# A change to a kernel

A Trainium2 kernel in raw Bass. Each change is traced through the code before it is run; then its result is given, and at the end why.

## The inputs

From the reference program:

~~~python
D_MODEL = 1024
BATCH = 1
SEQ = 2048
DEPTH = 1
PLE_DIM = 256
HG_HEADS = 8
HG_KEY = 128
HG_VAL = 128
HG_KWIDTH = HG_HEADS * HG_KEY
HG_WIDTH = HG_HEADS * HG_VAL
HG_CHUNK = 64
S5_GROUP = 16
S5_WIDTH = 512
S5_GROUPS = S5_WIDTH // S5_GROUP
S5_STATE = 64
DT_MIN = 0.001
DT_MAX = 0.1
NORM_EPS = 1e-6
IN_SIZES = (HG_KWIDTH, HG_KWIDTH, HG_WIDTH, HG_WIDTH, S5_WIDTH, S5_WIDTH, D_MODEL, D_MODEL)
IN_COLS = HG_KWIDTH * 2 + HG_WIDTH * 2 + S5_WIDTH * 2 + D_MODEL * 2
kernel_name = "hybrid_hgrn2_s5_gated_block"
_drawn_inputs = setup_inputs
def setup_inputs(seed: int = 0) -> dict:
    key = jax.random.key(seed)
    ks = jax.random.split(key, 24)
    n = lambda k, shape, scale: jax.random.normal(k, shape, jnp.float32) * scale
    L, G, N, C = DEPTH, S5_GROUPS, S5_STATE, S5_GROUP
    a_im_base = jnp.pi * jnp.arange(N, dtype=jnp.float32)
    return {
        "x": n(ks[0], (BATCH, SEQ, D_MODEL), 1.0),
        "p": n(ks[1], (DEPTH, BATCH, SEQ, PLE_DIM), 1.0),
        "norm_g": 1.0 + n(ks[2], (L, D_MODEL), 0.02),
        "w_in": n(ks[3], (L, D_MODEL, IN_COLS), D_MODEL ** -0.5),
        "hg_lb": n(ks[4], (DEPTH + 1, HG_KWIDTH), 0.1),
        "hg_norm_g": 1.0 + n(ks[5], (L, HG_WIDTH), 0.02),
        "w_o_hg": n(ks[6], (L, HG_WIDTH, D_MODEL), HG_WIDTH ** -0.5),
        "s5_a_re": -0.5 + n(ks[7], (L, G, N), 0.01),
        "s5_a_im": a_im_base[None, None, :] + n(ks[8], (L, G, N), 0.01),
        "s5_log_dt": jax.random.uniform(ks[9], (L, G), jnp.float32, math.log(DT_MIN), math.log(DT_MAX)),
        "s5_b_re": n(ks[10], (L, G, N, C), (2.0 * C) ** -0.5),
        "s5_b_im": n(ks[11], (L, G, N, C), (2.0 * C) ** -0.5),
        "s5_c_re": n(ks[12], (L, G, C, N), N ** -0.5),
        "s5_c_im": n(ks[13], (L, G, C, N), N ** -0.5),
        "s5_d": n(ks[14], (L, G, C), 1.0),
        "w_glu": n(ks[15], (L, S5_WIDTH, 2 * S5_WIDTH), S5_WIDTH ** -0.5),
        "b_glu": n(ks[16], (L, 2 * S5_WIDTH), 0.01),
        "w_o_s5": n(ks[17], (L, S5_WIDTH, D_MODEL), S5_WIDTH ** -0.5),
        "w_out": n(ks[18], (L, D_MODEL, D_MODEL), D_MODEL ** -0.5),
        "ple_norm_g": 1.0 + n(ks[19], (L, D_MODEL), 0.02),
        "w_ple": n(ks[20], (L, PLE_DIM, D_MODEL), PLE_DIM ** -0.5),
        "w_ple_gate": n(ks[21], (L, D_MODEL, D_MODEL), D_MODEL ** -0.5),
        "final_norm_g": 1.0 + n(ks[22], (D_MODEL,), 0.02),
    }
def setup_inputs(seed=0):
    import zlib
    import numpy as np
    out = dict(_drawn_inputs(seed))
    spreads = {}
    factors = {'norm_g': 4.389,
     'hg_norm_g': 60.724,
     's5_a_re': 64.0,
     's5_a_im': 52.616,
     's5_log_dt': 53.472,
     's5_b_re': 64.0,
     's5_b_im': 64.0,
     's5_c_re': 64.0,
     's5_c_im': 64.0,
     'b_glu': 168.24,
     'ple_norm_g': 200.0,
     'final_norm_g': 22.472,
     'p': 3.542,
     'w_ple': 3.544,
     'w_ple_gate': 5.042}
    for name, (base, spread) in spreads.items():
        noise = np.random.default_rng([zlib.crc32(name.encode()), seed]).standard_normal(out[name].shape)
        drawn = base * np.exp(spread * noise) if base else spread * noise
        out[name] = __import__('jax').numpy.asarray(drawn.astype(out[name].dtype))
    for name, factor in factors.items():
        out[name] = (out[name] * factor).astype(out[name].dtype)
    return out
~~~

## The kernel

This version passes the check below. Parts that the changes do not touch are left out, as marked.

~~~python
from contextlib import ExitStack
import concourse.bass as bass
from concourse import mybir
F32 = mybir.dt.float32
F32R = mybir.dt.float32r
U32 = mybir.dt.uint32
ALU = mybir.AluOpType
ACT = mybir.ActivationFunctionType
ds = bass.ds
P = 128
SEQ = 2048
D = 1024
KT = D // P
TT = 512
NT = SEQ // TT
HEADS = 8
CH = 64
NCH = TT // CH
NPAIR = TT // P
EPS = 1e-6
S5W = 512
S5KT = S5W // P
# ... lines 23 to 25 left out
GC = 16
NS = 64
SC = 8
NCK = SEQ // SC
# ... lines 30 to 32 left out
QB, FB, IB, GB = 0, 8, 16, 24
UB, ZB, HB, SB = 32, 36, 40, 48
class Bufs:
    keep = None
    def __init__(self, nc, tag):
        self.nc, self.tag, self.stack, self.nums = nc, tag, ExitStack(), []
    def __enter__(self):
        self.stack.__enter__()
        return self
    def __exit__(self, *a):
        return self.stack.__exit__(*a)
    def sb(self, name, shape, dt=F32):
        return self.stack.enter_context(self.nc.sbuf_tensor(f"{self.tag}_{name}", shape, dt))
    def ps(self, name, shape=(P, TT)):
        return self.stack.enter_context(self.nc.psum_tensor(f"{self.tag}_{name}", list(shape), F32))
    def sem(self, name):
        s = self.stack.enter_context(self.nc.semaphore(f"{self.tag}_{name}"))
        self.nums.append(s.num)
        return s
    def pool_dma_sem(self, name):
        return self.keep.enter_context(self.nc.semaphore(f"{self.tag}_{name}"))
    def clear(self):
        nums = sorted(self.nums)
        starts = [n for n in nums if n - 1 not in nums]
        ends = [n for n in nums if n + 1 not in nums]
        for lo, hi in zip(starts, ends):
            self.nc.gpsimd.sem_clear(range(lo, hi + 1))
        self.nc.all_engine_barrier()
    def block(self):
        self.stack.callback(self.clear)
        return self.stack.enter_context(self.nc.Block())
def split_matmuls(pe, out, w_hi, w_lo, u_hi, u_lo, first, last):
    pe.matmul(out, w_hi, u_hi, start=first, stop=False)
    pe.matmul(out, w_hi, u_lo, start=False, stop=False)
    return pe.matmul(out, w_lo, u_hi, start=False, stop=last)
def prefetch(sp, c, blocks):
    for half, src in enumerate(blocks):
        dst = c["raw"][:, half]
        if len(src.shape) == 4:
            dst, src = dst.rearrange("p (b k) c -> p b k c", b=src.shape[0]), src.rearrange("b p k c -> p b k c")
        sp.dma_start(dst, src).then_inc(c["prefetched"][half], 16)
def prefetched(sp, c, number, raw_in):
# ... lines 75 to 206 stand in the diff
        qe = m.sb("qe", [P, NPAIR, 3, CH])
        ke = m.sb("ke", [P, NPAIR, 3, CH])
# ... lines 209 to 221 left out
        pf, pg, pi, pq = (m.ps(n) for n in ("pf", "pg", "pi", "pq"))
        pk, pv, psc, po = (m.ps(n) for n in ("pk", "pv", "psc", "po"))
        raw_in = [m.sem(f"raw_in{i}") for i in range(2)]
        w_hi_done, w_lo_done, proj_done = m.sem("w_hi"), m.sem("w_lo"), m.sem("proj")
        turned, kv_done, o_done, ms_done = (m.sem(n) for n in ("turned", "kv", "o", "ms"))
        sigf, sigg, iv_done, lf_done = (m.sem(n) for n in ("sigf", "sigg", "ivc", "lfd"))
        coef_done, e2_done, e1_done = m.sem("coefd"), m.sem("e2"), m.sem("e1")
        ivn_done, osq_done, ln_done, rstd_done = (m.sem(n) for n in ("ivn", "osqd", "ln", "rstdd"))
        ken_done, masked, states, sg_done = (m.sem(n) for n in ("kend", "masked", "states", "sgd"))
        lfin_done, scan_done, arg_done, d_done = (m.sem(n) for n in ("lfin", "scan", "arg", "d"))
        ke_done, qe_done, yn_done, y_done = (m.sem(n) for n in ("ked", "qed", "yn", "yd"))
        k_near_done, k_far_done, q_near_done, q_far_done = (m.sem(n) for n in ("knear", "kfar", "qnear", "qfar"))
# ... lines 234 to 240 stand in the diff
                head(h, False, False)
# ... lines 242 to 259 stand in the diff
                for t in range(NT - 1 if last else NT):
# ... lines 261 to 274 stand in the diff
                    ins = split_matmuls(pe, out[:], w_hi[:, kind, k], w_lo[:, kind, k], u_hi[:, k, at], u_lo[:, k, at],
                                        k == 0, k == KT - 1)
                ins.then_inc(proj_done, 1)
            def turn(s, first):
# ... lines 279 to 281 left out
                for p in range(NPAIR):
                    at = slice(p * P, (p + 1) * P)
                    pe.transpose(pk[:, at], ke[:, p, 1:3].rearrange("p a j -> p (a j)"), c["ident"][:]).then_inc(turned, 1)
                pe.wait_ge(iv_done, s + 1)
                for p in range(NPAIR):
                    at = slice(p * P, (p + 1) * P)
                    pe.transpose(pv[:, at], iv[:, at], c["ident"][:]).then_inc(turned, 1)
# ... lines 289 to 338 left out
            attend(STEPS - 1, False)
            mean_square(STEPS - 1)
# ... lines 341 to 347 stand in the diff
                act.activation(ivn[:].rearrange("p a n -> p (a n)"), pv[:], ACT.Copy).then_inc(ivn_done, 1)
            def scale_states(s, new_head):
                for p in range(1 if new_head else 0, NPAIR):
                    act.wait_ge(g_done, s * NPAIR + p)
                    act.activation(S[:, p], G[:, (p + 1) % 2], ACT.Copy, scale=coef[:, 2 * p:2 * p + 1]).then_inc(states, 1)
            def norm(s, first):
# ... lines 354 to 356 left out
                act.activation(osq[:], po[:], ACT.Square).then_inc(osq_done, 1)
                act.wait_ge(osq_done, s + 1)
                act.activation(osq_hi[:], osq[:], ACT.Copy).then_inc(osq_hi_done, 1)
                act.wait_ge(ms_done, s + 1)
                act.activation(osq[:], psc[:], ACT.Ln, scale=1.0 / P, bias=c["eps"][:]).then_inc(ln_done, 1)
                act.wait_ge(ln_done, s + 1)
                act.activation(osq[:], osq[:], ACT.Exp, scale=-0.5).then_inc(rstd_done, 1)
            def head(h, first, last):
                for t in range(NT):
# ... lines 366 to 384 left out
                    act.activation(lf[:], lf[:], ACT.Ln).then_inc(lf_done, 1)
# ... lines 386 to 388 left out
                    act.activation(coef[:], coef[:], ACT.Exp).then_inc(coef_done, 1)
                    act.wait_ge(d_done, n + 1)
                    act.activation(b[:], lf[:], ACT.Exp, scale=-1.0).then_inc(e2_done, 1)
                    act.activation(lf[:], lf[:], ACT.Exp).then_inc(e1_done, 1)
                    act.wait_ge(proj_done, n * 4 + 3)
                    act.activation(iv[:], pi[:], ACT.Copy).then_inc(iv_done, 1)
                    if split:
                        round_weights(h + 1, 2)
                    if recur:
                        norm(n - 1, first and t == 1)
# ... lines 399 to 406 stand in the diff
            norm(STEPS - 1, False)
        @block.vector
        def _(dve):
            mids = b[:].rearrange("p (n j) -> p n j", j=CH)[:, :, CH // 2 - 1:CH // 2]
            ends = b[:].rearrange("p (n j) -> p n j", j=CH)[:, :, CH - 1:CH]
            chunks = lambda x: x[:].rearrange("p (n j) -> p n j", j=CH)
            half = lambda x, i: x[:].rearrange("p (a b j) -> p a b j", b=2, j=CH)[:, :, i]
# ... lines 414 to 420 stand in the diff
                dve.wait_ge(turned, (s + 1) * 3 * NPAIR)
                dve.tensor_copy(ken[:].rearrange("p a n -> p (a n)"), pk[:]).then_inc(ken_done, 1)
                dve.copy_predicated(sT[:], c["causal"][:].rearrange("p (a n) -> p a n", a=1).to_broadcast([P, NPAIR, P]).bitcast(U32),
# ... lines 424 to 446 left out
                dve.scalar_tensor_tensor(y[:], po[:], c["hg_g"][:, ds(h, 1)], osq[:], ALU.mult, ALU.mult).then_inc(yn_done, 1)
                dve.wait_ge(yn_done, s + 1)
                dve.tensor_tensor(y[:], y[:], sg[:, t % 2], ALU.mult).then_inc(y_done, 1)
            def head(h, first, last):
                for t in range(NT):
# ... lines 452 to 457 left out
                    dve.tensor_scalar(lf[:], sig[:], c["omlb"][:, ds(h, 1)], c["lb"][:, ds(h, 1)], ALU.mult,
                                      ALU.add).then_inc(lfin_done, 1)
# ... lines 460 to 467 left out
                    dve.tensor_tensor_scan(b[:], c["restart"][:], lf[:], 0.0, ALU.mult, ALU.add).then_inc(scan_done, 1)
# ... lines 469 to 494 left out
                    dve.scalar_tensor_tensor(qe[:, :, 2], half(pq, 1), c["nomlb"][:, ds(h, 1)], half(lf, 1), ALU.mult, ALU.mult
                                             ).then_inc(q_near_done, 1)
                    dve.scalar_tensor_tensor(qe[:, :, 0], half(pq, 0), c["nomlb"][:, ds(h, 1)], half(lf, 0), ALU.mult, ALU.mult
                                             ).then_inc(qe_done, 1)
                    dve.wait_ge(q_near_done, n + 1)
                    dve.tensor_tensor(qe[:, :, 1], qe[:, :, 2], second, ALU.mult).then_inc(q_far_done, 1)
                    if recur:
# ... lines 502 to 510 stand in the diff
            turned_scores(STEPS - 1)
            carry_state(STEPS - 1, False, False)
# ... lines 513 to 521 stand in the diff
        w_lo = m.sb("w_lo", [P, 2, KT, P], F32R)
        stage = m.sb("stage", [P, NT, TT])
# ... lines 524 to 538 left out
        Z = m.sb("Z", [P, 2, SC + 1, GC])
# ... lines 540 to 549 left out
        ps = [m.ps(f"ps{t}") for t in range(NT)]
        py = [m.ps(f"py{q}") for q in range(2)]
        px, pin = m.ps("px"), m.ps("pin")
        raw_in = [m.sem(f"raw_in{i}") for i in range(2)]
        par_in, u_in = m.sem("par_in"), [m.sem(f"u_in{i}") for i in range(2)]
        w_hi_done, w_lo_done, proj_done = m.sem("w_hi_d"), m.sem("w_lo_d"), m.sem("proj")
        sig_done, staged, stored = m.sem("sig"), m.sem("staged"), m.pool_dma_sem("stored")
# ... lines 557 to 564 left out
        block = m.block()
        def slots(engine, body):
# ... lines 567 to 570 left out
            with engine.Fori(1, PAIRS // 2 - 1) as i:
                for r in range(2):
                    body(i * 2 + (Z_BLOCKS + r), i * 2 + r, r, False, False)
            for p in (PAIRS - 2, PAIRS - 1):
                body(Z_BLOCKS + p, p, p % 2, False, p == PAIRS - 1)
# ... lines 576 to 582 stand in the diff
                    sp.dma_start(U[:, r, q], src).then_inc(u_in[r], 16)
            def body(b, p, r, first, last):
                if not (last or (p is not None and isinstance(p, int) and p == PAIRS - 2)):
                    sp.wait_ge(w_lo_done, b + 1)
# ... lines 587 to 593 stand in the diff
                    if not first:
                        sp.wait_ge(y_done, p)
                    load_u(p + 1, 1 - r)
                sp.wait_ge(msb_done, p * 2 + 2)
                for j in range(SC):
# ... lines 599 to 605 stand in the diff
                             (dt[NS:P], a["s5_log_dt"][1:2].to_broadcast([NS, PAIRS]))):
                sp.dma_start(dst, src).then_inc(par_in, 16)
            slots(sp, body)
            sp.wait_ge(w_lo_done, NB)
            prefetch(sp, c, [a["w_glu"][0:2], a["w_glu"][2:4]])
            sp.wait_ge(gelu_done, PAIRS)
            for q in range(2):
                sp.dma_start(a["ys"][GRP - 2 + q].rearrange("c j n -> j c n"), ysb[:, 1, q]).then_inc(last_y_out, 16)
            sp.wait_ge(last_y_out, 32)
        @block.gpsimd
        def _(pool):
            pool.iota(nn[:], pattern=[[1, NCK]], base=0, channel_multiplier=0,
                      allow_small_or_imprecise_dtypes=True).then_inc(consts_done, 1)
            pool.iota(kk[:, 0:SC + 1], pattern=[[1, SC + 1]], base=0, channel_multiplier=0,
                      allow_small_or_imprecise_dtypes=True).then_inc(consts_done, 1)
            pool.iota(kk[:, SC + 1:NL], pattern=[[-1, SC]], base=SC - 1, channel_multiplier=0,
                      allow_small_or_imprecise_dtypes=True).then_inc(consts_done, 1)
            pool.memset(w_intra[:], 0.0).then_inc(zeroed, 1)
            pool.memset(Hp[:], 0.0).then_inc(zeroed, 1)
            pool.wait_ge(zeroed, 2)
            def store_y(p, r):
                pool.wait_ge(gelu_done, p + 1)
                for q in range(2):
                    dst = a["ys"][ds(p * 2 + q, 1)].rearrange("a c j n -> (a j) c n")
                    pool.dma_start(dst, ysb[:, r, q]).then_inc(ys_out[r], 16)
            def body(b, p, r, first, last):
                if p is not None and not first:
# ... lines 633 to 646 stand in the diff
                pool.wait_ge(ys_out[r], 16 * PAIRS - 32 * r)
        @block.tensor
        def _(pe):
            def project(b, r, t, first, ks=range(KT)):
                if not first and ks[0] == 0:
                    pe.wait_ge(staged, (b - 1) * NT + t + 1)
                at = slice(t * TT, (t + 1) * TT)
                for k in ks:
                    ins = split_matmuls(pe, ps[t][:], w_hi[:, r, k], w_lo[:, r, k], u_hi[:, k, at], u_lo[:, k, at],
                                        k == 0, k == KT - 1)
                if ks[-1] == KT - 1:
                    ins.then_inc(proj_done, 1)
            def body(b, p, r, first, last):
                pe.wait_ge(w_lo_done, b + 1)
# ... lines 661 to 702 left out
        def _(act):
# ... lines 704 to 707 left out
            def round_weights(b, r):
                act.wait_ge(raw_in[r], (b // 2) * 16 + 16 if isinstance(b, int) else b * 8 - r * 8 + 16)
                act.activation(w_hi[:, r], raw[:, r], ACT.Copy).then_inc(w_hi_done, 1)
            def gelu(p, r):
# ... lines 712 to 714 left out
                for q in range(2):
                    ins = act.activation(ysb[:, r, q], py[q][:, 0:NCK], ACT.Gelu_apprx_tanh)
                ins.then_inc(gelu_done, 1)
            def body(b, p, r, first, last):
                if p is not None:
# ... lines 720 to 722 left out
                    act.activation(trig[:], trig[:], ACT.Sin, scale=TWO_PI).then_inc(trig_done, 1)
                    act.wait_ge(mats_done, p + 1)
                    act.activation(w_in_t[:].rearrange("p k n -> p (k n)"), px[:, 0:2 * P], ACT.Copy).then_inc(turned_done, 1)
                for t in range(NT):
# ... lines 727 to 736 stand in the diff
                    if t == 0:
                        if not last:
                            round_weights(b + 1, 1 - r)
            round_weights(0, 0)
# ... lines 741 to 750 left out
        def _(dve):
# ... lines 752 to 846 left out
                        dve.scalar_tensor_tensor(msb[:, q, 0], c["ident"][0:GC, 0:GC], dd[:, q, pc], src[:, 0:GC],
                                                 ALU.mult, ALU.add).then_inc(msb_done, 1)
# ... lines 849 to 870 left out
            def body(b, p, r, first, last):
                if p is not None:
# ... lines 873 to 882 stand in the diff
                elif not last:
                    split_weights(b + 1, 1 - r)
                if p is not None:
# ... lines 886 to 894 left out
def phase_tail(nc, c, a):
    BANKS, XS = 6, 4
# ... lines 897 to 905 left out
    with Bufs(nc, "t") as m:
        two = lambda n, kt: [m.sb(f"{n}_{x}", [P, kt, TT], F32R) for x in ("hi", "lo")]
# ... lines 908 to 912 left out
        raw = c["raw"][:].rearrange("p a k c -> p a (k c)")
        w_hi = m.sb("w_hi", [P, 2, KT * P], F32R)
        w_lo = m.sb("w_lo", [P, 2, KT * P], F32R)
# ... lines 916 to 920 left out
        sq, sumsq = m.sb("sq", [P, TT]), m.sb("sumsq", [P, TT])
        rstd = m.sb("rstd", [P, 2, TT])
        ps = [m.ps(f"ps{i}") for i in range(BANKS)]
        ms = [m.ps(f"ms{i}") for i in range(2)]
        filled = [m.sem(f"filled{i}") for i in range(BANKS)]
        drained = [m.sem(f"drained{i}") for i in range(BANKS)]
        raw_in = [m.sem(f"raw_in{i}") for i in range(2)]
# ... lines 928 to 930 left out
        h_in, stored = m.pool_dma_sem("h_in"), m.pool_dma_sem("stored")
        last_stored = m.sem("last_stored")
        w_hi_done, w_lo_done = m.sem("w_hi_d"), m.sem("w_lo_d")
# ... lines 934 to 937 left out
        sq_done, summed = m.sem("sq_d"), m.sem("summed")
        ms_done, ln_done, rstd_done = m.sem("ms_d"), m.sem("ln_d"), m.sem("rstd_d")
        n_set, n_hi_done, n_lo_done, fin_done = m.sem("n_set"), m.sem("n_hi"), m.sem("n_lo"), m.sem("fin")
        block = m.block()
# ... lines 942 to 990 left out
        def _(sp):
            weights = dict(glu="w_glu", os5="w_o_s5", ple="w_ple", ohg="w_o_hg", out="w_out", pgate="w_ple_gate")
            def load_weights(sec, i, half):
                n = KT // KTS[sec]
                sp.dma_start(raw[:, half].rearrange("p (b k c) -> p b k c", b=n, c=P),
                             a[weights[sec]][i * n:(i + 1) * n].rearrange("b p k c -> p b k c")).then_inc(raw_in[half], 16)
# ... lines 997 to 1022 left out
            def unit(sec, t, body, u, i, first, last):
# ... lines 1024 to 1027 left out
                if nxt:
                    sp.wait_ge(w_lo_done, u + 1)
# ... lines 1030 to 1036 stand in the diff
                sp.wait_ge(fin_done, (NT - 1) * KT + k + 1)
                sp.dma_start(a["out"][k, :, (NT - 1) * TT:], h[:, k]).then_inc(last_stored, 16)
            sp.wait_ge(last_stored, 16 * KT)
        XPRO = [("y", k) for k in range(S5KT)] + [("o", k) for k in range(KT)]
        XBODY = [("p", k) for k in range(PLEKT)] + XPRO
# ... lines 1042 to 1044 left out
        def _(pool):
# ... lines 1046 to 1149 left out
            def round_weights(half, loads):
                act.wait_ge(raw_in[half], loads)
                act.activation(w_hi[:, half], raw[:, half], ACT.Copy).then_inc(w_hi_done, 1)
            def one_over_rms(which, t, preload=True):
                if preload:
                    act.preload_act_table_set("natural_log_exp_and_others")
                if which and not (isinstance(t, int) and t == 0):
                    act.wait_ge(fin_done, t * KT)
                act.wait_ge(ms_done, t * 2 + which + 1)
                act.activation(rstd[:, which], ms[which][:], ACT.Ln, scale=1.0 / D, bias=c["eps"][:]).then_inc(ln_done, 1)
                act.wait_ge(ln_done, t * 2 + which + 1)
                act.activation(rstd[:, which], rstd[:, which], ACT.Exp, scale=-0.5).then_inc(rstd_done, 1)
            def square(number, k):
                if not (isinstance(number, int) and number == 0):
                    act.wait_ge(summed, number)
                act.activation(sq[:], h[:, k], ACT.Square).then_inc(sq_done, 1)
# ... lines 1166 to 1258 left out
                dve.scalar_tensor_tensor(xn[:, k % 2], h[:, k], c["ple_g"][:, k:k + 1], rstd[:, 0], ALU.mult, ALU.mult
                                         ).then_inc(n_set, 1)
# ... lines 1261 to 1284 left out
                        dve.scalar_tensor_tensor(r[:, half], p_, c["b_glu"][:, i:i + 1], sgb[:, i % 2], ALU.add, ALU.mult
                                                 ).then_inc(drained[x.bank], 1)
# ... lines 1287 to 1339 left out
                dve.scalar_tensor_tensor(h[:, k], h[:, k], c["fin_g"][:, k:k + 1], rstd[:, 1], ALU.mult, ALU.mult
                                         ).then_inc(fin_done, 1)
# ... lines 1342 to 1348 left out
def build(nc, a):
    with ExitStack() as keep, Bufs(nc, "c") as m:
        Bufs.keep = keep
        c = dict(norm_g=m.sb("norm_g", [P, KT]), ple_g=m.sb("ple_g", [P, KT]), fin_g=m.sb("fin_g", [P, KT]),
                 hg_g=m.sb("hg_g", [P, HEADS]), b_glu=m.sb("b_glu", [P, KT]), lb=m.sb("lb", [P, HEADS]),
                 omlb=m.sb("omlb", [P, HEADS]), nomlb=m.sb("nomlb", [P, HEADS]), eps=m.sb("eps", [P, 1]),
                 ones=m.sb("ones", [P, P], F32R), ident=m.sb("ident", [P, P]), causal=m.sb("causal", [P, P]),
# ... lines 1356 to 1367 stand in the diff
               gates=(2 * KT, P, SEQ))
def columns(v):
# ... lines 1370 to 1384 left out
    half = glu.shape[0] // 2
    laid_out = dict(
        x=time_last(x[0]), p=time_last(p[0, 0]), norm_g=columns(norm_g[0]), w_in=weight_blocks(w_in[0]),
        hg_lb=hg_lb.reshape(2, HEADS, P).transpose(2, 0, 1), hg_norm_g=columns(hg_norm_g[0]), w_o_hg=weight_blocks(w_o_hg[0]),
# ... lines 1389 to 1406 left out
~~~

## The check

Each version is built for the chip and then run in the instruction-level simulator with its race detector on. The run must end, and the outputs must be finite and agree with the reference within bounds. A version can fail by a data race, a semaphore race, a deadlock, NaN or inf, wrong values, a read of memory that it has not written, or a refusal by the build. The simulator fills memory that was never written with NaN and refuses most reads of bytes that still belong to an earlier tile. The race detector takes semaphore waits and drains, with what follows from them, as order. Queue order serves between TensorE's matmuls and transposes, except in the row-tile case below; on another engine it does not order a compute instruction's write after an earlier compute instruction's read, whatever the distance. It also counts as data races, when nothing orders them, two engines on one PSUM bank and 32-partition quadrant, reads included; two matmuls from different row tiles of one tiling mode into one bank and quadrant; and two Pool instructions in which different Q7 cores both read or both write the same 16 partitions, the cores being counted from each operand's start partition. A wait on an engine's compute instruction covers its earlier compute instructions. Most reads of SBUF or PSUM bytes last written under another tensor's name are refused, padding included.

## Change 1, to the kernel above

~~~diff
--- before.py
+++ after.py
@@ -75,132 +75,22 @@
     for half in range(2):
         sp.wait_ge(c["prefetched"][half], 16 * number + 16)
         sp.sem_inc(raw_in[half], 16)
-def phase_norm_in(nc, c, a, u_hi, u_lo):
+def phase_head(nc, c, a, xs, u_hi, u_lo):
     FIRST = 4
-    with Bufs(nc, "n0") as m:
-        xs = c["xs"]
-        sq = m.sb("sq", [P, 2, TT])
-        rstd = m.sb("rstd", [P, 2, TT])
-        u = m.sb("u", [P, 4, TT])
-        lb2 = m.sb("lb2", [P, 2, HEADS])
-        lbm = m.sb("lbm", [P, HEADS])
-        lbs = m.sb("lbs", [P, HEADS])
-        ms = m.ps("ms", (P, NT, TT))
-        first_in, x_in = [m.sem(f"first_in{i}") for i in range(FIRST)], [m.sem(f"x_in{i}") for i in range(1, NT)]
-        small_in = m.sem("small_in")
-        sq_done, ms_done, ln_done, rstd_done = (m.sem(n) for n in ("sq", "ms", "ln", "rstd"))
-        u_done, hi_done, lo_done = (m.sem(n) for n in ("u", "hi", "lo"))
-        ones_done, lb_done, lbe_done = m.sem("ones"), m.sem("lb"), m.sem("lbe")
-        mk = m.sem("masks")
-        block = m.block()
-        @block.sync
-        def _(sp):
-            for i in range(FIRST):
-                ks = slice(i * KT // FIRST, (i + 1) * KT // FIRST)
-                sp.dma_start(xs[:, ks, 0:TT], a["x"][:, ks, 0:TT]).then_inc(first_in[i], 16)
-            for dst, src in ((c["norm_g"][:], a["norm_g"]), (c["ple_g"][:], a["ple_norm_g"]),
-                             (c["fin_g"][:], a["final_norm_g"]), (c["hg_g"][:], a["hg_norm_g"]),
-                             (c["b_glu"][:], a["b_glu"]), (lb2[:], a["hg_lb"])):
-                sp.dma_start(dst, src).then_inc(small_in, 16)
-            for t in range(1, NT):
-                sp.dma_start(xs[:, :, t * TT:(t + 1) * TT], a["x"][:, :, t * TT:(t + 1) * TT]).then_inc(x_in[t - 1], 16)
-            prefetch(sp, c, [a["w_in"][FB], a["w_in"][GB]])
-        @block.gpsimd
-        def _(pool):
-            pool.memset(c["ones"][:].bitcast(F32), 1.0).then_inc(ones_done, 1)
-            pool.memset(c["ident"][:], 0.0).then_inc(mk, 1)
-            pool.memset(c["causal"][:], 1.0).then_inc(mk, 1)
-            pool.memset(c["restart"][:], 1.0).then_inc(mk, 1)
-            pool.wait_ge(mk, 3)
-            pool.affine_select(out=c["ident"][:], in_=c["ident"][:], compare_op=ALU.not_equal, fill=1.0,
-                               base=0, pattern=[[-1, P]], channel_multiplier=1).then_inc(mk, 1)
-            pool.affine_select(out=c["causal"][:], in_=c["causal"][:], compare_op=ALU.is_ge, fill=0.0,
-                               base=0, pattern=[[1, P]], channel_multiplier=-1).then_inc(mk, 1)
-            pool.memset(c["restart"][:].rearrange("p (n j) -> p n j", j=CH)[:, :, 0:1], 0.0).then_inc(mk, 1)
-        @block.tensor
-        def _(pe):
-            pe.wait_ge(ones_done, 1)
-            for n in range(NT * KT):
-                t, k = n // KT, n % KT
-                pe.wait_ge(sq_done, n + 1)
-                pe.matmul(ms[:, t], c["ones"][:].bitcast(F32), sq[:, n % 2], start=k == 0, stop=k == KT - 1).then_inc(ms_done, 1)
-        @block.scalar
-        def _(act):
-            def square(n):
-                t, k = n // KT, n % KT
-                if t == 0 and k % (KT // FIRST) == 0:
-                    act.wait_ge(first_in[k // (KT // FIRST)], 16)
-                elif k == 0:
-                    act.wait_ge(x_in[t - 1], 16)
-                if n >= 2:
-                    act.wait_ge(ms_done, n - 1)
-                act.activation(sq[:, n % 2], xs[:, k, t * TT:(t + 1) * TT], ACT.Square).then_inc(sq_done, 1)
-            def one_over_rms(t):
-                act.wait_ge(ms_done, KT * (t + 1))
-                if t >= 2:
-                    act.wait_ge(u_done, KT * (t - 1))
-                act.activation(rstd[:, t % 2], ms[:, t], ACT.Ln, scale=1.0 / D, bias=c["eps"][:]).then_inc(ln_done, 1)
-                act.wait_ge(ln_done, t + 1)
-                act.activation(rstd[:, t % 2], rstd[:, t % 2], ACT.Exp, scale=-0.5).then_inc(rstd_done, 1)
-            for k in range(KT):
-                square(k)
-            act.preload_act_table_set("natural_log_exp_and_others")
-            act.wait_ge(lb_done, 1)
-            one_over_rms(0)
-            act.wait_ge(lb_done, 3)
-            act.activation(lb2[:], lb2[:], ACT.Exp).then_inc(lbe_done, 1)
-            for t in range(NT):
-                for k in range(KT):
-                    n = t * KT + k
-                    act.wait_ge(u_done, n + 1)
-                    act.activation(u_hi[:, k, t * TT:(t + 1) * TT], u[:, n % 4], ACT.Copy).then_inc(hi_done, 1)
-                    if t + 1 < NT and k < KT // 2:
-                        square(t * KT + KT + 2 * k)
-                        square(t * KT + KT + 2 * k + 1)
-                    if t + 1 < NT and k == KT - 2:
-                        one_over_rms(t + 1)
-        @block.vector
-        def _(dve):
-            def split_lo(n):
-                t, k = n // KT, n % KT
-                dve.wait_ge(hi_done, n + 1)
-                at = slice(t * TT, (t + 1) * TT)
-                dve.tensor_tensor(u_lo[:, k, at], u[:, n % 4], u_hi[:, k, at].bitcast(F32), ALU.subtract).then_inc(lo_done, 1)
-            dve.memset(c["eps"][:], EPS).then_inc(lb_done, 1)
-            dve.wait_ge(small_in, 16 * 6)
-            dve.tensor_tensor(lbm[:], lb2[:, 0], lb2[:, 1], ALU.max).then_inc(lb_done, 1)
-            dve.wait_ge(lb_done, 2)
-            dve.tensor_tensor(lb2[:], lb2[:], lbm[:].rearrange("p (a h) -> p a h", a=1).to_broadcast([P, 2, HEADS]),
-                              ALU.subtract).then_inc(lb_done, 1)
-            for t in range(NT):
-                dve.wait_ge(rstd_done, t + 1)
-                for k in range(KT):
-                    n = t * KT + k
-                    if n >= 4:
-                        dve.wait_ge(lo_done, n - 3)
-                    dve.scalar_tensor_tensor(u[:, n % 4], xs[:, k, t * TT:(t + 1) * TT], c["norm_g"][:, k:k + 1], rstd[:, t % 2],
-                                             ALU.mult, ALU.mult).then_inc(u_done, 1)
-                    if n >= 2:
-                        split_lo(n - 2)
-                if t == 0:
-                    dve.wait_ge(lbe_done, 1)
-                    dve.tensor_tensor(lbs[:], lb2[:, 0], lb2[:, 1], ALU.add).then_inc(lb_done, 1)
-                    dve.wait_ge(lb_done, 4)
-                    dve.reciprocal(lbs[:], lbs[:]).then_inc(lb_done, 1)
-                    dve.wait_ge(lb_done, 5)
-                    dve.tensor_tensor(c["lb"][:], lb2[:, 0], lbs[:], ALU.mult).then_inc(lb_done, 1)
-                    dve.wait_ge(lb_done, 6)
-                    dve.tensor_scalar(c["omlb"][:], c["lb"][:], -1.0, 1.0, ALU.mult, ALU.add).then_inc(lb_done, 1)
-                    dve.tensor_scalar(c["nomlb"][:], c["lb"][:], 1.0, None, ALU.subtract).then_inc(lb_done, 1)
-            split_lo(NT * KT - 2)
-            split_lo(NT * KT - 1)
-def phase_hgrn(nc, c, a, u_hi, u_lo):
     STEPS = HEADS * NT
     KIND = [FB, GB, IB, QB]
+    NW = NCK // NT
     with Bufs(nc, "hg") as m:
         raw = c["raw"]
         w_hi = m.sb("w_hi", [P, 4, KT, P], F32R)
         w_lo = m.sb("w_lo", [P, 4, KT, P], F32R)
+        with Bufs(nc, "n0") as first_bufs:
+            raw_b = first_bufs.sb("raw_b", [P, 2, KT, P])
+            stage = first_bufs.sb("stage", [P, S5KT, TT])
+            sq = first_bufs.sb("sq", [P, 4, TT])
+            sumsq = first_bufs.sb("sumsq", [P, 2, TT])
+            rstd = first_bufs.sb("rstd", [P, 2, TT])
+            lb2, lbm, lbs = (first_bufs.sb(n, [P, k, HEADS]) for n, k in (("lb2", 2), ("lbm", 1), ("lbs", 1)))
         sig = m.sb("sig", [P, TT])
         lf = m.sb("lf", [P, TT])
         b = m.sb("b", [P, TT])
@@ -234,7 +124,16 @@
         r_done, g_done, psc_zeroed, span_done = (m.sem(n) for n in ("r", "g", "psc_zeroed", "span_d"))
         osq_hi_done, osq_lo_done = m.sem("osq_hi_d"), m.sem("osq_lo_d")
         zeroed, o_out, last_out = m.sem("zeroed"), m.pool_dma_sem("o_out"), m.sem("last_out")
+        first_in, x_in = [m.sem(f"first_in{i}") for i in range(FIRST)], [m.sem(f"x_in{i}") for i in range(1, NT)]
+        raw_b_in, small_in = [m.sem(f"raw_b_in{i}") for i in range(2)], m.sem("small_in")
+        u_stored = [m.sem(f"u_stored{i}") for i in range(S5KT)]
+        w_hi_b_done, w_lo_b_done = m.sem("w_hi_b"), m.sem("w_lo_b")
+        sq_done, added, xms_done, xln_done, xrstd_done = (m.sem(n) for n in ("sq", "added", "xms", "xln", "xrstd"))
+        u_done, hi_done, lo_done = (m.sem(n) for n in ("u", "hi", "lo"))
+        u_filled, u_staged = m.sem("u_filled"), m.sem("u_staged")
+        ones_done, lb_done, lbe_done, mk = m.sem("ones"), m.sem("lb"), m.sem("lbe"), m.sem("masks")
         block = m.block()
+        tile_of = lambda t: slice(t * TT, (t + 1) * TT)
         def heads(engine, head):
             head(0, True, False)
             with engine.Fori(1, HEADS - 1) as h:
@@ -242,18 +141,42 @@
             head(HEADS - 1, False, True)
         @block.sync
         def _(sp):
+            def load_weights(h, kind):
+                sp.wait_ge(w_lo_done, h * 4 + kind + 1)
+                sp.dma_start(raw[:, kind % 2], a["w_in"][ds(h + KIND[kind], 1)].rearrange("a p k c -> (a p) k c")
+                             ).then_inc(raw_in[kind % 2], 16)
             def head(h, first, last):
                 for kind in range(2 if first else 0, 4):
-                    sp.wait_ge(w_lo_done, h * 4 + kind - 1)
-                    sp.dma_start(raw[:, kind % 2], a["w_in"][ds(h + KIND[kind], 1)].rearrange("a p k c -> (a p) k c")
-                                 ).then_inc(raw_in[kind % 2], 16)
-            prefetched(sp, c, 0, raw_in)
+                    load_weights(h, kind)
+            def store_u(t, b):
+                sp.wait_ge(u_staged, t * S5KT + b + 1)
+                dst = a["us"].rearrange("(k g) c j n -> k (g c) j n", k=S5KT)[b, :, :, t * NW:(t + 1) * NW]
+                sp.dma_start(dst, stage[:, b].rearrange("p (j n) -> p j n", j=SC)).then_inc(u_stored[b], 16)
+            for i in range(FIRST):
+                ks = slice(i * KT // FIRST, (i + 1) * KT // FIRST)
+                sp.dma_start(xs[:, ks, 0:TT], a["x"][:, ks, 0:TT]).then_inc(first_in[i], 16)
+            for i in range(2):
+                sp.dma_start(raw[:, i], a["w_in"][UB + i]).then_inc(raw_in[i], 16)
+            for dst, src in ((c["norm_g"][:], a["norm_g"]), (lb2[:], a["hg_lb"]), (c["hg_g"][:], a["hg_norm_g"])):
+                sp.dma_start(dst, src).then_inc(small_in, 16)
+            for i in range(2):
+                sp.dma_start(raw_b[:, i], a["w_in"][UB + 2 + i]).then_inc(raw_b_in[i], 16)
+            for t in range(1, NT):
+                sp.dma_start(xs[:, :, tile_of(t)], a["x"][:, :, tile_of(t)]).then_inc(x_in[t - 1], 16)
+            for dst, src in ((c["ple_g"][:], a["ple_norm_g"]), (c["fin_g"][:], a["final_norm_g"]), (c["b_glu"][:], a["b_glu"])):
+                sp.dma_start(dst, src).then_inc(small_in, 16)
+            for t in range(NT):
+                for b in range(S5KT):
+                    if t == NT - 1 and b < 2:
+                        load_weights(0, b)
+                    store_u(t, b)
             heads(sp, head)
-            sp.wait_ge(w_lo_done, HEADS * 4)
-            prefetch(sp, c, [a["w_in"][UB], a["w_in"][UB + 1]])
+            sp.wait_ge(w_lo_done, HEADS * 4 + 2)
+            prefetch(sp, c, [a["w_in"][ZB], a["w_in"][ZB + 1]])
             sp.wait_ge(y_done, STEPS)
             sp.dma_start(a["o_gated"][HEADS - 1, :, (NT - 1) * TT:], y[:]).then_inc(last_out, 16)
             sp.wait_ge(last_out, 16)
+            sp.wait_ge(small_in, 16 * 6)
         @block.gpsimd
         def _(pool):
             def head(h, first, last):
@@ -261,14 +184,64 @@
                     pool.wait_ge(y_done, h * NT + t + 1)
                     pool.dma_start(a["o_gated"][ds(h, 1), :, t * TT:(t + 1) * TT].rearrange("a p n -> (a p) n"),
                                    y[:]).then_inc(o_out, 16)
+            pool.memset(c["ones"][:].bitcast(F32), 1.0).then_inc(ones_done, 1)
+            pool.memset(c["ident"][:], 0.0).then_inc(mk, 1)
+            pool.memset(c["causal"][:], 1.0).then_inc(mk, 1)
+            pool.memset(c["restart"][:], 1.0).then_inc(mk, 1)
+            pool.wait_ge(mk, 3)
+            pool.affine_select(out=c["ident"][:], in_=c["ident"][:], compare_op=ALU.not_equal, fill=1.0,
+                               base=0, pattern=[[-1, P]], channel_multiplier=1).then_inc(mk, 1)
+            pool.affine_select(out=c["causal"][:], in_=c["causal"][:], compare_op=ALU.is_ge, fill=0.0,
+                               base=0, pattern=[[1, P]], channel_multiplier=-1).then_inc(mk, 1)
+            pool.memset(c["restart"][:].rearrange("p (n j) -> p n j", j=CH)[:, :, 0:1], 0.0).then_inc(mk, 1)
+            for i in range(2):
+                pool.wait_ge(w_hi_b_done, i + 1)
+                pool.tensor_tensor(w_lo[:, 2 + i], raw_b[:, i], w_hi[:, 2 + i].bitcast(F32), ALU.subtract).then_inc(w_lo_b_done, 1)
+            for t in range(1, NT):
+                for k in range(1, KT):
+                    pool.wait_ge(sq_done, t * KT + k + 1)
+                    if k == 1 and t >= 3:
+                        pool.wait_ge(xms_done, KT + t - 2)
+                    elif k > 1:
+                        pool.wait_ge(added, (t - 1) * (KT - 1) + k - 1)
+                    before = sq[:, 0] if k == 1 else sumsq[:, t % 2]
+                    pool.tensor_tensor(sumsq[:, t % 2], before, sq[:, k % 4], ALU.add).then_inc(added, 1)
+            pool.wait_ge(sigf, 1)
             pool.memset(sT[:], 0.0).then_inc(zeroed, 1)
             heads(pool, head)
             pool.wait_ge(o_out, 16 * STEPS - 16)
         @block.tensor
         def _(pe):
+            def normed_blocks(t):
+                for half in range(2):
+                    pair = (2 * half, 2 * half + 1)
+                    if t == 0:
+                        pe.wait_ge((w_lo_done, w_lo_b_done)[half], 2)
+                    else:
+                        pe.wait_ge(u_staged, (t - 1) * S5KT + pair[1] + 1)
+                    for k in range(KT):
+                        if half == 0:
+                            pe.wait_ge(lo_done, t * KT + k + 1)
+                        elif k == 3 and t + 1 < NT:
+                            pe.wait_ge(added, (t + 1) * (KT - 1))
+                            pe.matmul((pk, pv)[(t + 1) % 2][:], c["ones"][:].bitcast(F32), sumsq[:, (t + 1) % 2],
+                                      start=True, stop=True).then_inc(xms_done, 1)
+                        for b in pair:
+                            ins = split_matmuls(pe, (pf, pg, pi, pq)[b][:], w_hi[:, b, k], w_lo[:, b, k],
+                                                u_hi[:, k, tile_of(t)], u_lo[:, k, tile_of(t)], k == 0, k == KT - 1)
+                            if k == KT - 1:
+                                ins.then_inc(u_filled, 1)
+            pe.wait_ge(ones_done, 1)
+            for k in range(KT):
+                pe.wait_ge(sq_done, k + 1)
+                pe.matmul(pk[:], c["ones"][:].bitcast(F32), sq[:, k % 4], start=k == 0, stop=k == KT - 1).then_inc(xms_done, 1)
+            for t in range(NT):
+                normed_blocks(t)
             def project(n, t, kind, new_weights):
                 if new_weights:
-                    pe.wait_ge(w_lo_done, n + kind + 1)
+                    pe.wait_ge(w_lo_done, n + kind + 3)
+                if isinstance(n, int) and n == 0:
+                    pe.wait_ge(u_staged, (NT - 1) * S5KT + kind + 1)
                 out = (pf, pg, pi, pq)[kind]
                 at = slice(t * TT, (t + 1) * TT)
                 for k in range(KT):
@@ -341,7 +314,7 @@
         @block.scalar
         def _(act):
             def round_weights(h, kind):
-                act.wait_ge(raw_in[kind % 2], (h * 2 + kind // 2 + 1) * 16)
+                act.wait_ge(raw_in[kind % 2], (h * 2 + kind // 2 + 2) * 16)
                 act.activation(w_hi[:, kind], raw[:, kind % 2], ACT.Copy).then_inc(w_hi_done, 1)
             def turned_iv(s):
                 act.wait_ge(turned, s * 3 * NPAIR + 2 * NPAIR)
@@ -399,8 +372,75 @@
                     if split:
                         act.wait_ge(proj_done, n * 4 + 4)
                         round_weights(h + 1, 3)
-            for kind in range(4):
+            def square(t, k):
+                if t == 0:
+                    act.wait_ge(first_in[k // (KT // FIRST)], 16)
+                    if k >= 4:
+                        act.wait_ge(xms_done, k - 3)
+                else:
+                    act.wait_ge(x_in[t - 1], 16)
+                    if k >= 4:
+                        act.wait_ge(added, (t - 1) * (KT - 1) + max(k - 4, 1))
+                    elif t >= 2:
+                        act.wait_ge(added, (t - 2) * (KT - 1) + k + 4)
+                act.activation(sq[:, k % 4], xs[:, k, tile_of(t)], ACT.Square).then_inc(sq_done, 1)
+            def one_over_rms(t):
+                act.wait_ge(xms_done, KT + t)
+                if t >= 2:
+                    act.wait_ge(u_done, KT * (t - 1))
+                act.activation(rstd[:, t % 2], (pk, pv)[t % 2][:], ACT.Ln, scale=1.0 / D, bias=c["eps"][:]).then_inc(xln_done, 1)
+                act.wait_ge(xln_done, t + 1)
+                act.activation(rstd[:, t % 2], rstd[:, t % 2], ACT.Exp, scale=-0.5).then_inc(xrstd_done, 1)
+            def round_u(t, k):
+                act.wait_ge(u_done, t * KT + k + 1)
+                act.activation(u_hi[:, k, tile_of(t)], xs[:, k, tile_of(t)], ACT.Copy).then_inc(hi_done, 1)
+            def drain(t, b):
+                act.wait_ge(u_filled, t * S5KT + b + 1)
+                if t >= 1:
+                    act.wait_ge(u_stored[b], t * 16)
+                act.activation(stage[:, b].rearrange("p (j n) -> p j n", j=SC),
+                               (pf, pg, pi, pq)[b][:].rearrange("p (n j) -> p j n", j=SC), ACT.Copy).then_inc(u_staged, 1)
+            act.preload_act_table_set("natural_log_exp_and_others")
+            for k in range(KT):
+                square(0, k)
+            act.wait_ge(lb_done, 1)
+            one_over_rms(0)
+            for k in range(KT):
+                if k < 2:
+                    act.wait_ge(raw_in[k], 16)
+                    act.activation(w_hi[:, k], raw[:, k], ACT.Copy).then_inc(w_hi_done, 1)
+                round_u(0, k)
+                if 2 <= k < 4:
+                    act.wait_ge(raw_b_in[k - 2], 16)
+                    act.activation(w_hi[:, k], raw_b[:, k - 2], ACT.Copy).then_inc(w_hi_b_done, 1)
+                elif k >= 4:
+                    square(1, k - 4)
+            for k in range(4, KT):
+                square(1, k)
+            drain(0, 0)
+            drain(0, 1)
+            act.wait_ge(lb_done, 3)
+            act.activation(lb2[:], lb2[:], ACT.Exp).then_inc(lbe_done, 1)
+            one_over_rms(1)
+            for t in range(1, NT):
+                for k in range(KT):
+                    round_u(t, k)
+                    if t + 1 < NT:
+                        square(t + 1, k)
+                    if k == 2:
+                        drain(t - 1, 2)
+                        drain(t - 1, 3)
+                for kind in range(2):
+                    drain(t, kind)
+                    if t == NT - 1:
+                        round_weights(0, kind)
+                if t + 1 < NT:
+                    one_over_rms(t + 1)
+            for kind in range(2, 4):
+                drain(NT - 1, kind)
                 round_weights(0, kind)
+            for sem in u_stored:
+                act.wait_ge(sem, NT * 16)
             heads(act, head)
             turned_iv(STEPS - 1)
             scale_states(STEPS - 1, False)
@@ -414,7 +454,7 @@
             second = coef[:].rearrange("p (a b) -> p a b", b=2)[:, :, 1:2].to_broadcast([P, NPAIR, CH])
             col = lambda x: x.rearrange("p (n a) -> p n a", a=1)
             def split_weights(h, kind):
-                dve.wait_ge(w_hi_done, h * 4 + kind + 1)
+                dve.wait_ge(w_hi_done, h * 4 + kind + 3)
                 dve.tensor_tensor(w_lo[:, kind], raw[:, kind % 2], w_hi[:, kind].bitcast(F32),
                                   ALU.subtract).then_inc(w_lo_done, 1)
             def turned_scores(s):
@@ -502,9 +542,44 @@
                         gate(n - 1, h - 1 if t == 0 else h, (t - 1) % NT)
                     if split:
                         split_weights(h + 1, 3)
+            def normalise(t, k):
+                dve.scalar_tensor_tensor(xs[:, k, tile_of(t)], xs[:, k, tile_of(t)], c["norm_g"][:, k:k + 1], rstd[:, t % 2],
+                                         ALU.mult, ALU.mult).then_inc(u_done, 1)
+            def split_u(t, k):
+                dve.wait_ge(hi_done, t * KT + k + 1)
+                dve.tensor_tensor(u_lo[:, k, tile_of(t)], xs[:, k, tile_of(t)], u_hi[:, k, tile_of(t)].bitcast(F32),
+                                  ALU.subtract).then_inc(lo_done, 1)
+            def lower_bounds():
+                dve.tensor_tensor(lbm[:, 0], lb2[:, 0], lb2[:, 1], ALU.max).then_inc(lb_done, 1)
+                dve.wait_ge(lb_done, 2)
+                dve.tensor_tensor(lb2[:], lb2[:], lbm[:].to_broadcast([P, 2, HEADS]), ALU.subtract).then_inc(lb_done, 1)
+                dve.wait_ge(lbe_done, 1)
+                dve.tensor_tensor(lbs[:, 0], lb2[:, 0], lb2[:, 1], ALU.add).then_inc(lb_done, 1)
+                dve.wait_ge(lb_done, 4)
+                dve.reciprocal(lbs[:, 0], lbs[:, 0]).then_inc(lb_done, 1)
+                dve.wait_ge(lb_done, 5)
+                dve.tensor_tensor(c["lb"][:], lb2[:, 0], lbs[:, 0], ALU.mult).then_inc(lb_done, 1)
+                dve.wait_ge(lb_done, 6)
+                dve.tensor_scalar(c["omlb"][:], c["lb"][:], -1.0, 1.0, ALU.mult, ALU.add).then_inc(lb_done, 1)
+                dve.tensor_scalar(c["nomlb"][:], c["lb"][:], 1.0, None, ALU.subtract).then_inc(lb_done, 1)
+            dve.memset(c["eps"][:], EPS).then_inc(lb_done, 1)
             dve.memset(psc[:], 0.0).then_inc(psc_zeroed, 1)
+            dve.wait_ge(small_in, 16 * 3)
+            for t in range(NT):
+                dve.wait_ge(xrstd_done, t + 1)
+                for k in range(KT):
+                    normalise(t, k)
+                    if t == 0 and k < 2:
+                        dve.wait_ge(w_hi_done, k + 1)
+                        dve.tensor_tensor(w_lo[:, k], raw[:, k], w_hi[:, k].bitcast(F32), ALU.subtract).then_inc(w_lo_done, 1)
+                    if k >= 1:
+                        split_u(t, k - 1)
+                split_u(t, KT - 1)
+                if t == 0:
+                    lower_bounds()
             for kind in range(4):
                 split_weights(0, kind)
+            dve.wait_ge(sigf, 1)
             dve.memset(R[:], 0.0).then_inc(r_done, 1)
             dve.wait_ge(zeroed, 1)
             heads(dve, head)
@@ -513,9 +588,8 @@
             split_square(STEPS - 1)
             gate(STEPS - 1, HEADS - 1, NT - 1)
 def phase_s5(nc, c, a, u_hi, u_lo):
-    NB, U_BLOCKS, Z_BLOCKS = 24, S5KT, 2 * S5KT
+    NB, Z_BLOCKS = 20, S5KT
     NL = 2 * SC + 1
-    NW = NCK // NT
     with Bufs(nc, "s5") as m:
         raw = c["raw"]
         w_hi = m.sb("w_hi", [P, 2, KT, P], F32R)
@@ -576,7 +650,7 @@
         @block.sync
         def _(sp):
             def load_weights(b, r):
-                sp.dma_start(raw[:, r], a["w_in"][ds(b + UB, 1)].rearrange("a p k c -> (a p) k c")).then_inc(raw_in[r], 16)
+                sp.dma_start(raw[:, r], a["w_in"][ds(b + ZB, 1)].rearrange("a p k c -> (a p) k c")).then_inc(raw_in[r], 16)
             def load_u(p, r):
                 for q in range(2):
                     src = a["us"][ds(p * 2 + q, 1)].rearrange("a c j n -> (a j) c n")
@@ -587,7 +661,6 @@
                     load_weights(b + 2, r)
                 if p is None:
                     if b == Z_BLOCKS - 1:
-                        sp.wait_ge(stored, 16 * NT * U_BLOCKS)
                         load_u(0, 0)
                     return
                 if not last:
@@ -599,7 +672,7 @@
                     rows = slice(j * GC, (j + 1) * GC)
                     sp.dma_start(w_intra[rows, r, :, j * GC:P], msb[:, :, 0:SC - j].rearrange("c q j d -> c q (j d)")
                                  ).then_inc(intra_in, 16)
-            prefetched(sp, c, 1, raw_in)
+            prefetched(sp, c, 0, raw_in)
             for dst, src in ((are[:], a["s5_a_re"]), (aim[:], a["s5_a_im"]), (bre[:], a["s5_b_re"]), (bim[:], a["s5_b_im"]),
                              (cre[:], a["s5_c_re"]), (cim[:], a["s5_c_im"]), (dd[:], a["s5_d"]),
                              (dt[0:NS], a["s5_log_dt"][0:1].to_broadcast([NS, PAIRS])),
@@ -633,14 +706,9 @@
                     store_y(p - 1, 1 - r)
                 for t in range(NT):
                     pool.wait_ge(staged, b * NT + t + 1)
-                    if p is None and b < U_BLOCKS:
-                        dst = a["us"].rearrange("(k g) c j n -> k (g c) j n", k=S5KT)[b, :, :, t * NW:(t + 1) * NW]
-                        src = stage[:, t].rearrange("p (j n) -> p j n", j=SC)
-                    else:
-                        out = a["silu_z"][b - U_BLOCKS:b - U_BLOCKS + 1] if p is None else a["gates"][ds(p, 1)]
-                        dst = out[:, :, t * TT:(t + 1) * TT].rearrange("a p n -> (a p) n")
-                        src = stage[:, t]
-                    pool.dma_start(dst, src).then_inc(stored, 16)
+                    out = a["silu_z"][b:b + 1] if p is None else a["gates"][ds(p, 1)]
+                    dst = out[:, :, t * TT:(t + 1) * TT].rearrange("a p n -> (a p) n")
+                    pool.dma_start(dst, stage[:, t]).then_inc(stored, 16)
                     pool.wait_ge(stored, (b * NT + t) * 16 + 16)
             slots(pool, body)
             for r in range(2):
@@ -727,10 +795,7 @@
                     act.wait_ge(proj_done, b * NT + t + 1)
                     if not (p is None and b == 0):
                         act.wait_ge(stored, ((b - 1) * NT + t) * 16 + 16)
-                    if p is None and b < U_BLOCKS:
-                        act.activation(stage[:, t].rearrange("p (j n) -> p j n", j=SC),
-                                       ps[t][:].rearrange("p (n j) -> p j n", j=SC), ACT.Copy).then_inc(staged, 1)
-                    elif p is None:
+                    if p is None:
                         act.activation(stage[:, t], ps[t][:], ACT.Sigmoid).then_inc(sig_done, 1)
                     else:
                         act.activation(stage[:, t], ps[t][:], ACT.Sigmoid).then_inc(staged, 1)
@@ -873,10 +938,10 @@
                     matrices, angles, taps, states = pair(p, r, first)
                     matrices()
                     angles()
-                if p is None and b >= U_BLOCKS:
+                if p is None:
                     for t in range(NT):
                         e = b * NT + t
-                        dve.wait_ge(sig_done, e - U_BLOCKS * NT + 1)
+                        dve.wait_ge(sig_done, e + 1)
                         dve.tensor_tensor(stage[:, t], ps[t][:], stage[:, t], ALU.mult).then_inc(staged, 1)
                         if t == 0:
                             split_weights(b + 1, 1 - r)
@@ -1030,7 +1095,7 @@
                     load_weights(nxt[0], nxt[1], parity(sec, body, t, i))
             for k in range(S5KT):
                 sp.dma_start(xa[:, k], y_source(k, 0)).then_inc(first_xa_in[k], 16)
-            prefetched(sp, c, 2, raw_in)
+            prefetched(sp, c, 1, raw_in)
             load_ein("glu", 0, 0)
             run(sp, unit)
             for k in range(KT):
@@ -1356,12 +1421,11 @@
                  restart=m.sb("restart", [P, TT]), raw=m.sb("raw", [P, 2, KT, P]),
                  prefetched=[m.sem(f"prefetched{i}") for i in range(2)])
         with Bufs(nc, "x") as mx:
-            c["xs"] = mx.sb("xs", [P, KT, SEQ])
+            xs = mx.sb("xs", [P, KT, SEQ])
         with Bufs(nc, "u") as mu:
             u_lo = mu.sb("lo", [P, KT, SEQ], F32R)
             u_hi = mu.sb("hi", [P, KT, SEQ], F32R)
-            phase_norm_in(nc, c, a, u_hi, u_lo)
-            phase_hgrn(nc, c, a, u_hi, u_lo)
+            phase_head(nc, c, a, xs, u_hi, u_lo)
             phase_s5(nc, c, a, u_hi, u_lo)
         phase_tail(nc, c, a)
 SCRATCH = dict(o_gated=(HEADS, P, SEQ), us=(GRP, GC, SC, NCK), ys=(GRP, GC, SC, NCK), silu_z=(S5KT, P, SEQ),
~~~

### Trace

1. The diff, in order.
- `phase_norm_in` and `phase_hgrn` merge into `phase_head`. `raw_b`, `stage`, `sq`, `sumsq`, `rstd` and `lb2` sit in a nested `Bufs` that closes before `sig`, `lf`, `b` are allocated.
- New semaphores include `raw_b_in`, `u_stored`, `u_filled` and `u_staged`.
- SP issues x, weights and small loads, then `store_u`.
- Pool builds the masks, `w_lo[:, 2:4]` and the square sums.
- PE adds `normed_blocks`, using `pf, pg, pi, pq` and `pk, pv`. Counts on `w_lo_done` and `raw_in` move by two weights and one load.
- ACT adds `square`, `one_over_rms`, `round_u`, `drain`. DVE normalises `xs` in place.
- `phase_s5` loses its U blocks (`NB` 24 to 20). Prefetch numbers drop by one. `build` passes `xs`.

2. Does `u_lo` over `xs` destroy live data? Both are [128, 8, 2048] fp32, 64 KiB, with `u_lo` allocated first after `xs` is released. `split_u(t, k)` reads `xs[:, k, tile]` and writes the same bytes as `u_lo`. It waits `hi_done`, hence after `round_u`; `square(t, k)` precedes through `xrstd_done`. No later line reads that `xs` tile, so it closes.

3. Are the `sq` slots safe? For t=0, k=4 waits `xms_done` 1, the matmul of slot 0. For t=1, k=0..3, `one_over_rms(0)` has waited `xms_done` 8. For t=1, k=4 and k=5 wait `added` 1, whose add reads slots 0 and 1; k=7 waits `added` 3. For t=2, k=0 waits `added` 4, the add that read slot 0 at k=4. `sumsq[:, 1]` is reused at t=3 after `xms_done` 9, the t=1 matmul. These close.

4. Are the masks ordered now that the barrier is gone? PE waits `w_lo_b_done` 2, a Pool instruction after both `affine_select`s. DVE waits `zeroed`, later still on Pool. Closed.

5. May hgrn buffers overwrite the n0 bytes early? ACT waits all `u_stored` at 64 before `heads`, and `sT` and `R` wait `sigf` 1. PE's projections come after the `w_lo_b_done` wait, and those of the first step (`n == 0`) wait `u_staged`. The overlay is ordered on the printed lines.

6. Is `small_in` a sound count? SP issues `norm_g`, `lb2`, `hg_g` with `small_in` += 16 each. It then issues two `raw_b` loads, three x loads, and `ple_g`, `fin_g`, `b_glu` on the same `small_in`, with no `sp.wait_ge` among them. DVE runs `dve.wait_ge(small_in, 16 * 3)`. The removed code waited `16 * 6`, the whole set.

7. Can the later increments meet that 48? The Trainium skill's page on DMA says that completion is not FIFO per issuing engine, and that two DMAs in flight on one semaphore let the later one's engine increments fill a wait meant for the earlier. Here six loads can be in flight, 96 in all, and 48 is an intermediate value. The x loads between them slow the later three but order nothing. `normalise(0, 0)` reads `norm_g` after this wait, and `lower_bounds` reads `lb2`. SP's later `wait_ge(small_in, 96)` comes far too late. This is an open finding: a wait that different increments can meet. By contrast, `first_in`, `x_in`, `raw_b_in` and `u_stored` have separate semaphores.

8. Do the weight counts agree? Two startup halves give `w_lo_done` 2; split (h, kind) is number h*4+kind+3. The load of (h, kind) waits the previous user of its half, h*4+kind+1. `raw_in` for (0,0) is 32 and for (0,2) is 48. The last head ends at 34, which the prefetch waits for. The formulas agree.

9. Does the end of the first part make progress? ACT's lines are:
`for kind in range(2, 4):` / `drain(NT - 1, kind)` / `round_weights(0, kind)`.
So the order is drain(3,2), round_weights(0,2), drain(3,3). `round_weights(0,2)` waits `raw_in[0]` >= (0+1+2)*16 = 48.

10. Who supplies 48? The UB load gives 16 and `load_weights(0, 0)` at t=3, b=0 gives 32. `load_weights(0, 2)` is in `head(0, True, False)`, after the whole store loop. That loop ends with `store_u(3, 3)`, which waits `u_staged` 3*4+3+1 = 16.

11. Who supplies 16? `u_staged` rises only in `drain`: drains (0,0) to (3,2) give 15, and the sixteenth is drain(3,3), after `round_weights(0,2)` on ACT's queue. ACT waits for SP's load while SP waits for ACT's drain. No other line raises either semaphore, so this is a certain cycle on any run that gets there.

12. Remaining places. `u_filled` counts 13 and 14 cover the last reads of `w_hi[:, 0]` and `w_hi[:, 1]` before `round_weights(0, 0)` and `(0, 1)`. In s5, `b * NT + t` now counts from the first Z block and `sig_done` is e+1, in step with `NB` 20. Prefetch numbers 0 and 1 match two prefetches. The `us` writes end before the phase barrier, through ACT's `u_stored` waits. Nothing new is found.

13. Weighing. Two faults stand. The cycle of steps 9 to 11 is certain but comes at the end of the norm part, after three and a half tiles of work. The `small_in` wait of step 6 is among DVE's first instructions, and its three later increments are unordered with it on every schedule, so a detector that checks waits against increments meets it well before the queues stop. The forecast is a semaphore race on `small_in`. The hang is the close alternative should the detector accept the order of loads issued on one queue.

Verdict before the run: it fails with a semaphore race (chance of passing: 2 in 100).

### Result

The version failed with a semaphore race.

~~~text
SemaphoreRace: DVE (I-3315) waits for semaphore $156 hg_small_in >= 48, which can be met by SP (I-58) (incremented it to 16), SP (I-59) (incremented it to 32), SP (I-60) (incremented it to 48) and also by SP (I-66) (incremented it to 64), SP (I-67) (incremented it to 80), SP (I-68) (incremented it to 96): on hardware the wait may pass after either.
~~~

## Trying a fix

Steps 6 and 7 found this. The DVE wait for `hg_small_in` >= 48 counts SP I-58 to I-60, but I-66 to I-68 can fill it. The repair separates the two groups' semaphores, keeping all loads early; steps 9 to 11 also require both last drains before `round_weights(0, 2)`.

~~~diff
--- before.py
+++ after.py
@@ -127,4 +127,5 @@
         first_in, x_in = [m.sem(f"first_in{i}") for i in range(FIRST)], [m.sem(f"x_in{i}") for i in range(1, NT)]
         raw_b_in, small_in = [m.sem(f"raw_b_in{i}") for i in range(2)], m.sem("small_in")
+        late_in = m.sem("late_in")
         u_stored = [m.sem(f"u_stored{i}") for i in range(S5KT)]
         w_hi_b_done, w_lo_b_done = m.sem("w_hi_b"), m.sem("w_lo_b")
@@ -165,5 +166,5 @@
                 sp.dma_start(xs[:, :, tile_of(t)], a["x"][:, :, tile_of(t)]).then_inc(x_in[t - 1], 16)
             for dst, src in ((c["ple_g"][:], a["ple_norm_g"]), (c["fin_g"][:], a["final_norm_g"]), (c["b_glu"][:], a["b_glu"])):
-                sp.dma_start(dst, src).then_inc(small_in, 16)
+                sp.dma_start(dst, src).then_inc(late_in, 16)
             for t in range(NT):
                 for b in range(S5KT):
@@ -177,5 +178,5 @@
             sp.dma_start(a["o_gated"][HEADS - 1, :, (NT - 1) * TT:], y[:]).then_inc(last_out, 16)
             sp.wait_ge(last_out, 16)
-            sp.wait_ge(small_in, 16 * 6)
+            sp.wait_ge(late_in, 16 * 3)
         @block.gpsimd
         def _(pool):
@@ -439,4 +440,5 @@
             for kind in range(2, 4):
                 drain(NT - 1, kind)
+            for kind in range(2, 4):
                 round_weights(0, kind)
             for sem in u_stored:
~~~

Only the three counted loads now raise `small_in`, and SP still collects the later three through `late_in` before the block ends. Both final drains bring `u_staged` to 16, so SP reaches `load_weights(0, 2)` before ACT needs its 48. One semaphore is added, with no SBUF or PSUM. The remaining risk is a hidden fault in the overlay or the left-out head lines; the printed counts close, so a pass is likely. Chance of passing: 82 in 100.

The patched version passed the check.

The pass confirms the two semaphore groups and a startup that ends; the patched version was not run on a chip. Both faults are cured, though no run tested the drain hunk alone. It gives up rounding `w_hi[:, 2]` ahead of `drain(NT - 1, 3)`. The try's cause says steps 9 to 11 "require both last drains before `round_weights(0, 2)`"; issuing `load_weights(0, 2)` ahead of `store_u(3, 3)` would also break the cycle.

## Why change 1 failed

The deciding rule is on the Trainium skill's page on DMA: completion is not FIFO per issuing engine, and increments of a later DMA in flight on a shared semaphore can fill a wait meant for an earlier one. Before the change the wait was for `16 * 6`, the whole set, so no other increment could meet it.

The cycle falls under a second rule: an engine's queue is taken in order, so two queues stop for good when each waits for an increment that stands behind the other's wait. Before the change, SP's weight loads stood behind no store that needed ACT's drains.

A chip could be harmed by the first fault too: DVE could read `c["norm_g"]` or `lb2` before it had landed. How often was not run.

The trace in hindsight. The forecast was right. Steps 6 and 7 decided it.

Step 13 is false in "after three and a half tiles of work": ACT stops after 15 of 16 drains, that is 3.75 tiles.

The result settles the doubt of step 7. It does not show the cycle of steps 9 to 11, since the run stopped at the race, but the code bears it out.

To carry over. When a change splits one group of DMA loads into early and late ones, check every increment of the semaphore that a wait for the early group does not count: it must be ordered after that wait or after the increments that the wait counts. Counting the late loads on another semaphore leaves no such increment. When weight loads and stores share a queue, also check that no load sits behind a store that needs work queued after that load's consumer.
